# A change to a kernel

A Trainium2 kernel in Tile. Each change is traced through the code before it is run; then its result is given, and at the end why.

## The inputs

From the reference program:

~~~python
D_MODEL = 1024
BATCH = 1
SEQ = 512
DEPTH = 1
DEC_BATCH = 8
DEC_SEQ = 1
PAST_LEN = 4096
PAGE_SIZE = 128
N_RET_HEADS = 4
RET_DK = 256
RET_DV = 512
RET_QK = N_RET_HEADS * RET_DK
RET_V = N_RET_HEADS * RET_DV
CHUNK = 128
ROPE_BASE = 10000.0
CONV_CH = D_MODEL
CONV_WIDTH = 31
CONV_STATE = CONV_WIDTH - 1
D_FF = -(-(8 * D_MODEL) // (3 * 256)) * 256
EPS = 1e-6
SPLITS = [RET_QK, RET_QK, RET_V, RET_V, CONV_CH, CONV_CH, D_MODEL, D_MODEL]
D_IN = sum(SPLITS)
SPLIT_IDX = [int(v) for v in np.cumsum(SPLITS)[:-1]]
kernel_name = "retention_conformer_parallel_decoder_step"
_first_inputs = setup_inputs
_narrow_inputs = setup_inputs
~~~

The reference program's inputs, by name, type and shape:

~~~text
x_prompt: float32 [1, 512, 1024]
x_sample: float32 [8, 1, 1024]
c_prompt: float32 [1, 1024]
c_sample: float32 [8, 1024]
state_ret: float32 [1, 8, 4, 256, 512]
state_conv: float32 [1, 8, 30, 1024]
w_in: float32 [1, 1024, 10240]
w_ada: float32 [1, 1024, 6144]
b_ada: float32 [1, 6144]
g_pre1: float32 [1, 1024]
g_post1: float32 [1, 1024]
g_pre2: float32 [1, 1024]
g_post2: float32 [1, 1024]
conv_w: float32 [1, 31, 1024]
conv_b: float32 [1, 1024]
conv_ln_g: float32 [1, 1024]
conv_ln_b: float32 [1, 1024]
w_conv_out: float32 [1, 1024, 1024]
ret_gn_g: float32 [1, 2048]
w_ret_out: float32 [1, 2048, 1024]
w_out: float32 [1, 1024, 1024]
w_ffn_gate: float32 [1, 1024, 2816]
w_ffn_up: float32 [1, 1024, 2816]
w_ffn_down: float32 [1, 2816, 1024]
~~~

## The kernel

This version passes the check below. Parts that the changes do not touch are left out, as marked.

~~~python
from collections import deque
import numpy as np
import concourse.bass as bass
import concourse.tile as tile
from concourse import mybir
F32 = mybir.dt.float32
F32R = mybir.dt.float32r
I32 = mybir.dt.int32
AF = mybir.ActivationFunctionType
ALU = mybir.AluOpType
AX = mybir.AxisListType
PSUM = bass.MemoryType.PSUM
DRAM = bass.MemoryType.DRAM
P = 128
D = 1024
KT = 8
L = 512
NB = 8
T = L + NB
HT = T // 2
NH = 4
DK = 256
DV = 512
CW = 31
CS = CW - 1
DFF = 2816
NF = DFF // P
PAST = 4096
EPS = 1e-6
# ... lines 30 to 35 stand in the diff
V_CW = 120
V_GDEC = 368
V_COLS = 384
C_ONE = 128
C_SEL = 256
C_COLS = 265
def log_gamma():
    f = np.float32
    return np.log(f(1.0) - np.exp(np.linspace(np.log(f(1.0 / 32.0)), np.log(f(1.0 / 512.0)), NH, dtype=f)))
# ... lines 45 to 50 stand in the diff
    def __init__(self, k, src, shape, split=True):
        self.k, self.src, self.shape, self.want_split = k, src, list(shape), split
        self.raw = self.hi = self.lo = None
    def load(self):
        self.raw = self.k.t4(self.shape)
        self.k.nc.sync.dma_start(self.raw, self.src)
    def split(self):
        if self.want_split:
            self.hi, self.lo = self.k.split(self.raw, self.shape, late=self.k.late_w)
            self.raw = None
class Ctx:
    def __init__(self, tc, pools):
        self.tc, self.nc = tc, tc.nc
        self.big, self.mid, self.small, self.acc, self.ps, self.dram = pools
# ... lines 65 to 67 left out
        self.hq, self.lq = deque(), deque()
# ... lines 69 to 72 left out
    def t4(self, shape, dt=F32):
        return self._t(self.big, shape, dt, "T4")
    def t2(self, shape, dt=F32):
        return self._t(self.mid, shape, dt, "T2")
    def sm(self, shape, tag, dt=F32):
        return self._t(self.small, shape, dt, tag)
    def pacc(self):
        return self._t(self.acc, [P, 2, 512], F32, "acc")
    def pps(self):
        return self._t(self.ps, [P, 512], F32, "ps")
# ... lines 83 to 92 left out
    def add(self, out, a, b):
        self.tt(out, a, b, ALU.add)
    def sub(self, out, a, b):
        self.tt(out, a, b, ALU.subtract)
    def mul(self, out, a, b):
        self.tt(out, a, b, ALU.mult)
    def stt(self, out, a, s, b, op0, op1):
        self.dve(out, extra=40)
        self.nc.vector.scalar_tensor_tensor(out=out, in0=a, scalar=s, in1=b, op0=op0, op1=op1)
    def ts(self, out, a, s1, s2, op0, op1=None):
        self.dve(out, rate=1.92, extra=60)
        if op1 is None:
            self.nc.vector.tensor_scalar(out, a, s1, None, op0=op0)
        else:
            self.nc.vector.tensor_scalar(out, a, s1, s2, op0=op0, op1=op1)
    def act(self, out, a, func, bias=None, scale=None):
        kw = {}
        if bias is not None:
            kw["bias"] = bias
        if scale is not None:
            kw["scale"] = scale
        self.nc.scalar.activation(out, a, func, **kw)
    def copy(self, out, a):
        self.nc.scalar.copy(out, a)
    def split(self, raw, shape, tiles=None, late=None):
        if tiles is None:
            tiles = (self.t4(shape, F32R), self.t4(shape, F32R))
        hi, lo = tiles
        self.copy(hi, raw)
        if late is None:
            late = self.late
        late.append(lambda: self.sub(lo, raw, hi.bitcast(F32)))
        return hi, lo
# ... lines 126 to 128 left out
    def rsqrt(self, m, alloc):
        i1 = alloc(I32)
        self.ts(i1, m.bitcast(I32), 1, None, ALU.logical_shift_right)
        y = alloc(F32)
        self.ts(y.bitcast(I32), i1, -1.0, MAGIC, ALU.mult, ALU.add)
        a = alloc(F32)
        for _ in range(3):
            self.mul(a, y, y)
            self.stt(a, a, -0.5, m, ALU.mult, ALU.mult)
            self.stt(y, a, 1.5, y, ALU.add, ALU.mult)
        return y
    def rsqrt_tasks(self, q, ps_ap, n, out):
        b = {}
        def f0():
# ... lines 143 to 147 left out
            self.ts(y.bitcast(I32), i1, -1.0, MAGIC, ALU.mult, ALU.add)
            b["m"], b["y"], b["a"] = m, y, self.t2([P, n])
        def it(last):
            def f():
                m, y, a = b["m"], b["y"], b["a"]
                self.mul(a, y, y)
                self.stt(a, a, -0.5, m, ALU.mult, ALU.mult)
                self.stt(y, a, 1.5, y, ALU.add, ALU.mult)
                if last:
                    out["r"] = y
            return f
        self.task(q, 800, f0)
        for i in range(3):
            self.task(q, 1100, it(i == 2))
    def mm(self, out, w, x, start, stop):
        self.nc.tensor.matmul(out, lhsT=w, rhs=x, start=start, stop=stop)
    def task(self, q, cost, fn, tag=None):
        q.append((cost, fn, tag))
    def flush(self, q, tag):
        while any(t[2] == tag for t in q):
            q.popleft()[1]()
    def background(self):
        while True:
            q = self.hq if self.hq else self.lq
            if not q or self.dve_t + (0 if q is self.hq else q[0][0]) > self.pe_t:
# ... lines 173 to 175 left out
    def run(self, items, dma_ahead, split_ahead):
        pieces, first = [], {}
        for i, it in enumerate(items):
            for p in it.pieces:
                if p not in first:
                    first[p] = len(pieces)
                    pieces.append(p)
        loaded = done = 0
        tops = [max([first[p] for p in it.pieces], default=-1) + 1 for it in items]
# ... lines 185 to 191 stand in the diff
            fresh = done < tops[i]
            while done < min(len(pieces), want):
                pieces[done].split()
                done += 1
            if fresh:
                self.settle(self.late_w)
            if it.pre:
                it.pre()
                self.settle(self.late)
            it.pe()
            self.pe_t += it.cost
            self.background()
# ... lines 204 to 209 stand in the diff
            self.settle(self.late_w)
            self.settle(self.late)
def layer_body(tc, ins, outs):
    nc = tc.nc
    with tc.tile_pool(name="big", bufs=T4_BUFS) as big, tc.tile_pool(name="mid", bufs=T2_BUFS) as mid, \
            tc.tile_pool(name="small", bufs=1) as small, \
            tc.tile_pool(name="acc", bufs=2, space=PSUM) as acc, \
            tc.tile_pool(name="ps", bufs=4, space=PSUM) as ps, \
            tc.tile_pool(name="dram", bufs=1, space=DRAM) as dram, tc.manual_schedule():
        emit(Ctx(tc, (big, mid, small, acc, ps, dram)), ins, outs)
def halves(ap2d):
    return ap2d.rearrange("p (a b) -> p a b", a=2)
def emit(k, ins, outs):
    nc = k.nc
    mul, add, sub = k.mul, k.add, k.sub
    vec = k.sm([P, V_COLS], "vec")
    cst = k.sm([P, C_COLS], "cst")
    cT = k.sm([P, KT, 9], "cT")
    nc.scalar.dma_start(cT, ins["cT"])
    nc.gpsimd.dma_start(vec, ins["vec"])
    nc.gpsimd.dma_start(cst, ins["cst"])
    ident = cst[:, 0:P]
    ones = cst[:, C_ONE:C_ONE + P]
    sel = cst[:18, C_SEL:C_SEL + 9]
    mod = k.sm([P, 48, 9], "mod")
    X = []
    for p in range(4):
        x = k.t4([P, 2, T])
        nc.sync.dma_start(x, ins["xT"][:, 2 * p:2 * p + 2, :])
        X.append(x)
    cs32 = k.sm([P, KT, 9], "cs32")
    k.act(cs32, cT, AF.Silu)
    cs = k.sm([P, KT, 18], "cs", F32R)
    k.copy(cs[:, :, 0:9].bitcast(F32R), cs32)
    sub(cs[:, :, 9:18], cs32, cs[:, :, 0:9].bitcast(F32))
    def ada_src(blk, i):
        return ins["w_ada"][blk, i]
# ... lines 247 to 253 left out
        def post():
            o = blk * 4
            add(mod[:, o:o + 4, :], pe.t.rearrange("p (a b) -> p a b", b=16)[:, 0:4, 0:9],
                vec[:, V_BADA + o:V_BADA + o + 4].unsqueeze(2).to_broadcast([P, 4, 9]))
        return Item(pe, post, cost=1800)
    def ada_item(blk, native=False):
        pcs = [Piece(k, ada_src(blk, i), [P, 2, 512], split=not native) for i in range(4)]
        box = {}
        def post():
            e = k.t2([P, 512])
            n = 9 if native else 18
            k.copy(e[:n, :], box["ps"][:n, :])
            box["e"] = e
        def step(i):
            def pe():
                if i == 0:
                    box["ps"] = k.pps()
                t = box["ps"]
                pc = pcs[i]
                for c in range(2):
                    kt = 2 * i + c
                    if native:
                        k.mm(t[:9, :], cs32[:, kt, :], pc.raw[:, c, :], kt == 0, kt == KT - 1)
                    else:
                        k.mm(t[:18, :], cs[:, kt, :], pc.hi[:, c, :], kt == 0, False)
                        k.mm(t[:18, :], cs[:, kt, :], pc.lo[:, c, :], False, kt == KT - 1)
            return Item(pe, post if i == 3 else None, [pcs[i]], 1720 if native else 870)
        return [step(i) for i in range(4)] + [ada_finish(blk, lambda: box["e"], 9 if native else 18)]
    def fold(t, n, out=None):
        o = out if out is not None else k.t2([P, n])
        add(o, t[:, 0, :], t[:, 1, :])
        return o
    def rms_scale(ps_ap, n):
        m = k.t2([P, n])
        k.ts(m, ps_ap, 1.0 / D, EPS, ALU.mult, ALU.add)
        return k.rsqrt(m, lambda dt: k.t2([P, n], dt))
    box = {}
    def x_stats():
        sq = []
        for p in range(4):
            s = k.t4([P, 2, T])
            k.act(s, X[p], AF.Square)
# ... lines 296 to 299 left out
        box["sum"] = fold(sq[0], T)
    def col_sum_pe(src, dst, scale_cost=0):
        def pe():
            t = k.pacc()
            box[dst] = t
            for a in range(2):
                k.mm(t[:, a, :HT], ones, box[src][:, a * HT:(a + 1) * HT], True, True)
        return pe
    def x_stats_post():
# ... lines 309 to 345 stand in the diff
                    k.mm(t[:, a, :HT], wh, xh, kt == 0, False)
                    k.mm(t[:, a, :HT], wh, xl, False, False)
                for a in sides:
                    xh, _ = xin(S, kt, a)
                    k.mm(t[:, a, :HT], wl, xh, False, kt == n - 1)
        return pe
    def gemm(src, S, post, n=KT, sides=(0, 1), piece=None):
# ... lines 353 to 359 stand in the diff
        return t[:, :, :HT]
# ... lines 361 to 378 stand in the diff
            def f():
                mul(h2[i], h2[i], w[:, 15 * i:15 * i + 15].unsqueeze(3).to_broadcast([P, 15, KT, NB]))
            return f
        def rd(i):
            def f():
                k.dve(h2[i])
                nc.vector.tensor_reduce(out=scv if i == 0 else red, in_=h2[i].rearrange("p t k b -> p k b t"),
                                        op=ALU.add, axis=AX.X)
                if i == 1:
                    add(scv, scv, red)
                    add(scv, scv, vec[:, V_CB:V_CB + 8].unsqueeze(2).to_broadcast([P, KT, NB]))
            return f
# ... lines 391 to 397 stand in the diff
            return vec[:, c:c + 1]
        def first():
            conv[p] = k.t4([P, 2, T])
            c, g = conv[p], glu[p]
            for s in range(2):
                j = 2 * p + s
                k.ts(c[:, s, 0:L], g[:, s, 0:L], wcol(s, 0), vec[:, V_CB + j:V_CB + j + 1], ALU.mult, ALU.add)
                k.stt(c[:, s, L:T], g[:, s, L:T], wcol(s, 0), scv[:, j, :], ALU.mult, ALU.add)
        def tap(sh):
            def f():
                c, g = conv[p], glu[p]
                for s in range(2):
                    k.stt(c[:, s, sh:L], g[:, s, 0:L - sh], wcol(s, sh), c[:, s, sh:L], ALU.mult, ALU.add)
                if sh == CW - 1:
                    del glu[p]
            return f
# ... lines 414 to 419 stand in the diff
            k.act(halves(g), pv(t), AF.Sigmoid)
            box["sig"] = g
        def post_u(t, j=j):
            if j % 2 == 0:
# ... lines 424 to 440 stand in the diff
    retacc = {}
    hd = [dict() for _ in range(NH)]
    def head_kq(h):
        d = hd[h]
        res = []
        for nm, base in (("k", 8 + 2 * h), ("q", 2 * h)):
            def post0(t, nm=nm):
                raw = k.t4([P, 2, T])
                tb = k.t2([P, T])
                mul(halves(raw[:, 0, :]), pv(t), cos)
                mul(halves(tb), pv(t), sin)
                d[nm + "raw"], d[nm + "tb"] = raw, tb
            def post1(t, nm=nm):
                raw, tb = d[nm + "raw"], d[nm + "tb"]
                tcr = k.t2([P, T])
                mul(halves(tcr), pv(t), sin)
                mul(halves(raw[:, 1, :]), pv(t), cos)
                sub(raw[:, 0, :], raw[:, 0, :], tcr)
                add(raw[:, 1, :], raw[:, 1, :], tb)
                d[nm] = k.split(raw, [P, 2, T])
                if nm == "q":
                    pr = k.sm([P, 2, NB], "qkprod")
                    mul(pr, d["qraw"][:, :, L:T], d["kraw"][:, :, L:T])
                    qs = k.sm([P, NB], "qkp")
                    add(qs, pr[:, 0, :], pr[:, 1, :])
                    d["qkp"] = qs
            res.append(gemm(win(base), H, post0))
            res.append(gemm(win(base + 1), H, post1))
        return res
    def head_rows(h):
        d = hd[h]
        def pe():
            t, u = k.pps(), k.pps()
            d["rows_ps"], d["qk_ps"] = t, u
            for i, nm in enumerate(("qraw", "kraw")):
                for dt in range(2):
                    nc.tensor.transpose(t[:NB, i * DK + dt * P:i * DK + (dt + 1) * P], d[nm][:, dt, L:T], ident)
            k.mm(u[:, 0:NB], ones, d["qkp"], True, True)
        def post():
            r = k.t2([P, 512])
            k.copy(r[:NB, :], d["rows_ps"][:NB, :])
            nc.gpsimd.dma_start(qk_rows[h], r[:NB, :].rearrange("b (i d) -> b i d", i=2))
            q16 = k.sm([P, NB], "qk16")
            k.ts(q16, d["qk_ps"][:, 0:NB], 1.0 / 16.0, None, ALU.mult)
            d["qk16"] = q16
        return Item(pe, post, cost=900)
# ... lines 487 to 499 left out
            def f():
                if b + 2 < NB:
                    load(b + 2)
                for vt in range(4):
                    junk = k.t2([P, DK])
                    k.dve_t += 345
                    nc.vector.tensor_tensor_reduce(out=junk, in0=s0[b][:, vt, :], in1=d["qb", b // 4][:, b % 4, :],
                                                   op0=ALU.mult, op1=ALU.add, scale=1.0, scalar=0.0,
                                                   accum_out=d["y0"][:, vt, b:b + 1])
                del s0[b]
# ... lines 510 to 520 left out
    def sample_gn1(h):
# ... lines 522 to 533 left out
        def post():
            red = k.sm([P, NB], "sg_r")
            k.dve_t += 120
            nc.vector.tensor_reduce(out=red, in_=vb(d["sps"][:, 0:4 * NB].rearrange("p (v b) -> p v b", v=4)),
                                    op=ALU.add, axis=AX.X)
            k.stt(d["sy"], red.unsqueeze(1).to_broadcast([P, 4, NB]), -1.0 / DV, d["sy"], ALU.mult, ALU.add)
            sq = k.sm([P, 4, NB], "sg_t")
            mul(sq, d["sy"], d["sy"])
            d["ssq"] = sq
        return Item(pe, post, cost=430, pre=pre)
    def sample_gn2(h):
# ... lines 545 to 549 left out
        def post():
            red = k.sm([P, NB], "sg_r")
            k.dve_t += 120
            nc.vector.tensor_reduce(out=red, in_=vb(d["sps"][:, 0:4 * NB].rearrange("p (v b) -> p v b", v=4)),
                                    op=ALU.add, axis=AX.X)
            k.ts(red, red, 1.0 / DV, EPS, ALU.mult, ALU.add)
            cnt = [0]
            def al(dt):
                cnt[0] += 1
                return k.sm([P, NB], f"sg_n{cnt[0]}", dt)
            r = k.rsqrt(red, al)
            mul(d["sy"], d["sy"], r.unsqueeze(1).to_broadcast([P, 4, NB]))
            mul(d["sy"], d["sy"], vec[:, V_GN + 4 * h:V_GN + 4 * h + 4].unsqueeze(2).to_broadcast([P, 4, NB]))
        return Item(pe, post, cost=430)
    def head_v(h):
        d = hd[h]
        d["v"] = {}
        res = []
        for vt in range(4):
            def post(t, vt=vt):
                if vt % 2 == 0:
                    d["v"][vt // 2] = k.t4([P, 2, T])
                v = d["v"][vt // 2]
                k.copy(halves(v[:, vt % 2, :]), pv(t))
                k.copy(vsm[:, h, vt, :], v[:, vt % 2, L:T])
            res.append(gemm(win(16 + 4 * h + vt), H, post))
        return res
    def head_kt(h):
# ... lines 578 to 585 left out
        def post():
            hi, lo = k.t4([P, 4, DK], F32R), k.t4([P, 4, DK], F32R)
            for jt in range(4):
                src = d["kt_ps"][jt // 2][:, (jt % 2) * DK:(jt % 2 + 1) * DK]
                g = vec[:, V_GDEC + 4 * h + jt:V_GDEC + 4 * h + jt + 1]
                k.act(hi[:, jt, :], src, AF.Copy, scale=g)
                k.late.append(lambda jt=jt, src=src, g=g: k.stt(lo[:, jt, :], src, g, hi[:, jt, :].bitcast(F32),
                                                                ALU.mult, ALU.subtract))
            d["kd"] = (hi, lo)
        return Item(pe, post, cost=900)
    def head_scores(h):
        d = hd[h]
        d["P"] = {}
        res = []
# ... lines 600 to 602 left out
        for jt in range(4):
# ... lines 604 to 616 left out
            def post(jt=jt, o=o):
                n = L - jt * P
                if jt % 2 == 0:
                    d["P"][jt // 2] = (k.t4([P, 2, L], F32R), k.t4([P, 2, L], F32R))
                hi, lo = d["P"][jt // 2]
                r = k.t2([P, L])
                mul(r[:, :n], d["s_ps"][:, o:o + n], d["D"][:, :n])
                c = slice(jt * P, L)
                k.split(r[:, :n], None, (hi[:, jt % 2, c], lo[:, jt % 2, c]))
            res.append(Item(pe, post, cost=6 * (L - i0) * 0.42, pre=pre if jt == 0 else None))
        return res
    def head_vt(h):
        d = hd[h]
        d["V"] = {}
        res = []
        for jt in range(4):
# ... lines 633 to 638 left out
            def post(jt=jt):
                if jt % 2 == 0:
                    d["V"][jt // 2] = (k.t4([P, 2, DV], F32R), k.t4([P, 2, DV], F32R))
                hi, lo = d["V"][jt // 2]
                k.split(d["v_ps"], None, (hi[:, jt % 2, :], lo[:, jt % 2, :]))
            res.append(Item(pe, post, cost=440))
        return res
    def head_g(h):
        d = hd[h]
        d["g"] = {}
        res = []
        for vt in range(4):
            def post(t, vt=vt):
                if vt % 2 == 0:
                    d["g"][vt // 2] = k.t4([P, 2, T])
                k.act(halves(d["g"][vt // 2][:, vt % 2, :]), pv(t), AF.Silu)
            res.append(gemm(win(32 + 4 * h + vt), H, post))
        return res
    def head_y(h):
# ... lines 658 to 660 left out
        res = []
        mv = k.sm([P, 4, 2], "gn_mv")
        for it in range(4):
# ... lines 664 to 674 left out
            def post(it=it):
# ... lines 676 to 690 left out
                for i in range(4):
                    if i % 2 == 0:
                        d["y"][i // 2] = k.t4([P, 2, DV])
                    k.act(d["y"][i // 2][:, i % 2, :], d["y_ps"][i], AF.Identity, bias=nb[:, i:i + 1],
                          scale=r[:, i:i + 1])
# ... lines 696 to 711 left out
        def post():
            s = k.t4([P, 2, DV])
            k.copy(s, d["st_ps"])
            nc.gpsimd.dma_start(outs["ret_p"][h].rearrange("t p v -> p t v"), s)
        return Item(pe, post, cost=5200)
    def head_yt(h):
        d = hd[h]
        d["gated"] = []
        res = []
# ... lines 721 to 727 left out
            def post(vt=vt):
                g = d["g"][vt // 2]
                s = vt % 2
                gn = vec[:, V_GN + 4 * h + vt:V_GN + 4 * h + vt + 1]
                k.stt(g[:, s, 0:L], d["yt_ps"], gn, g[:, s, 0:L], ALU.mult, ALU.mult)
                mul(g[:, s, L:T], g[:, s, L:T], d["sy"][:, vt, :])
                if s == 1:
                    d["gated"].append(k.split(g, [P, 2, T]))
            res.append(Item(pe, post, cost=440))
        return res
    def head_out(h):
        d = hd[h]
        res = []
        for i in range(4):
            pc = Piece(k, ins["w_ret_out"][h, i], [P, 2, 4, P])
            for s in range(2):
                m = 2 * i + s
                holder = {}
                def pe(pc=pc, s=s, holder=holder):
                    gemm_pe(lambda kt: (pc.hi[:, s, kt, :], pc.lo[:, s, kt, :]), 4, d["gated"], holder)()
                def post(m=m, holder=holder):
                    if h == 0:
                        if m % 2 == 0:
                            retacc[m // 2] = k.t4([P, 2, T])
                        k.copy(halves(retacc[m // 2][:, m % 2, :]), pv(holder["t"]))
                    else:
                        r = halves(retacc[m // 2][:, m % 2, :])
                        add(r, pv(holder["t"]), r)
# ... lines 756 to 770 left out
        k.task(k.lq, 620, f3, tag=key)
    def ln_mean():
        def post():
# ... lines 774 to 776 left out
            for p in range(4):
                def f(p=p):
                    sub(conv[p], conv[p], m.unsqueeze(1).to_broadcast([P, 2, T]))
                    s = k.t4([P, 2, T])
                    k.act(s, conv[p], AF.Square)
                    sq[p] = s
# ... lines 783 to 787 left out
                if p:
                    k.task(k.lq, 1150, g)
            def fin():
                box["lnv"] = fold(sq[0], T)
            k.task(k.lq, 620, fin, tag="lnv")
        return Item(col_sum_pe("lns", "lm"), post, cost=870, pre=lambda: k.flush(k.lq, "lns"))
    CO = []
    def ln_var():
        def post():
            t = box["lv"]
            b = {}
            def f0():
                m = k.t2([P, T])
                k.ts(halves(m), pv(t), 1.0 / D, EPS, ALU.mult, ALU.add)
                b["r"] = k.rsqrt(m, lambda dt: k.t2([P, T], dt))
            f0()
            for p in range(4):
                def f(p=p):
                    c = conv[p]
                    mul(c, c, b["r"].unsqueeze(1).to_broadcast([P, 2, T]))
                    for s in range(2):
                        kt = 2 * p + s
                        k.act(c[:, s, :], c[:, s, :], AF.Silu, bias=vec[:, V_LNB + kt:V_LNB + kt + 1],
                              scale=vec[:, V_LNG + kt:V_LNG + kt + 1])
                def g(p=p):
                    CO.append(k.split(conv[p], [P, 2, T]))
                    del conv[p]
                k.task(k.lq, 1150, f)
                k.task(k.lq, 1150, g, tag="co" if p == 3 else None)
        return Item(col_sum_pe("lnv", "lv"), post, cost=870, pre=lambda: k.flush(k.lq, "lnv"))
    def interleave(*seqs):
        out = []
        for grp in zip(*seqs):
            for g in grp:
                out += g if isinstance(g, list) else [g]
        return out
    for h in range(NH):
# ... lines 825 to 841 stand in the diff
        box2 = {}
        def go():
            s0, kb = box2["s0"], box["kb", h, b // 4]
            kv = k.t4([P, 4, DK])
            for vt in range(4):
                k.act(kv[:, vt, :], kb[:, b % 4, :], AF.Copy, scale=vsm[:, h, vt, b:b + 1])
            def fin():
                k.stt(s0, s0, GAMMA[h], kv, ALU.mult, ALU.add)
                nc.gpsimd.dma_start(outs["ret_s"][h, b], s0)
            k.late.append(fin)
        def load():
            if b % 4 == 0:
                box["kb", h, b // 4] = bcast_rows(h, 1, b // 4)
            box2["s0"] = k.t4([P, 4, DK])
            nc.gpsimd.dma_start(box2["s0"], ins["sret"][h, b])
# ... lines 857 to 859 left out
    def with_states(seq, limit, step=1):
        out = []
        start = ns[0]
        def state_item(i):
# ... lines 864 to 871 left out
            return Item(pe)
        for n, it in enumerate(seq):
            out.append(it)
            if n % step == 0 and ns[0] < limit:
                out.append(state_item(ns[0]))
                ns[0] += 1
        return out
    sgr = {}
    def gr_item(j):
        def post(t):
            if j % 2 == 0:
                sgr[j // 2] = k.t4([P, 2, T])
            k.act(halves(sgr[j // 2][:, j % 2, :]), pv(t), AF.Sigmoid)
# ... lines 885 to 891 stand in the diff
    for j in range(KT):
        def post_c(t, j=j):
            g = k.t2([P, T])
            k.act(halves(g), pv(t), AF.Sigmoid)
            box["sgc"] = g
        def post_o(t, j=j):
            p, s = j // 2, j % 2
            mc = k.t2([P, T])
            mul(halves(mc), pv(t), halves(box["sgc"]))
            r = retacc[p][:, s, :]
            mul(r, r, sgr[p][:, s, :])
            add(r, r, mc)
            if s == 1:
                MG.append(k.split(retacc[p], [P, 2, T]))
                del retacc[p], sgr[p]
        merge.append(gemm(win(72 + j), H, post_c))
        it = gemm(ins["w_conv_out"][j], CO, post_o)
        if j == 0:
            it.pre = lambda: k.flush(k.lq, "co")
        merge.append(it)
    fill = deque(it for b in range(4, 10) for it in ada2[b])
    def filled(seq, n):
        out = []
        for it in seq:
            out.append(it)
            if it.pieces:
# ... lines 918 to 920 left out
        return out
    items += filled(seq, 1)
    items += with_states(filled(merge, 1), 12, 3)
    items += fill
    fill.clear()
    MX = {}
    XR = []
    run2 = {}
    GT = k.sm([P, KT, 9], "GT")
# ... lines 930 to 953 stand in the diff
            x = k.t4([P, 2, T])
            nc.gpsimd.dma_start(x, ins["xT"][:, 2 * p:2 * p + 2, :])
            XR.append(x)
    def sum_pe(key, a):
# ... lines 958 to 973 stand in the diff
            src = box["sp"]
# ... lines 975 to 990 stand in the diff
            src = box["sp"]
            b = {}
            def pair(p):
                def f():
                    t = k.t2([P, 2, HT])
                    mul(t, side(XR[p], a), b["r"].unsqueeze(1).to_broadcast([P, 2, HT]))
                    n = HT if a == 0 else L - HT
                    for s in range(2):
                        kt = 2 * p + s
                        k.act(t[:, s, :n], t[:, s, :n], AF.Identity, bias=mod[:, 24 + kt, 0:1],
                              scale=AM2[:, kt, 0:1])
                        if a == 1:
                            mul(t[:, s, n:], t[:, s, n:], AM2[:, kt, 1:9])
                            add(t[:, s, n:], t[:, s, n:], mod[:, 24 + kt, 1:9])
                    if a == 0:
                        H2.append((k.t4([P, 2, T], F32R), k.t4([P, 2, T], F32R)))
                    hi, lo = H2[p]
                    k.split(t, None, (side(hi, a), side(lo, a)))
                return f
            k.rsqrt_tasks(k.hq, src[:, :HT], HT, b)
            for p in range(4):
                k.task(k.hq, 1300, pair(p), tag=f"pre2_{a}" if p == 3 else None)
        return post
    def gains():
        mul(GT, mod[:, 16:24, :], vec[:, V_POST1:V_POST1 + 8].unsqueeze(2).to_broadcast([P, KT, 9]))
        scale_of(AM2, V_PRE2, 32)
# ... lines 1017 to 1023 stand in the diff
    for j in range(KT):
        items.append(wout(j, (0,)))
    wb = [wout(j, (1,)) for j in range(KT)]
    items += wb[:1]
    items.append(Item(sum_pe("mix", 0), post1(0), cost=220))
    items += wb[1:7]
    items.append(Item(sum_pe("x1", 0), pre2(0), cost=220, pre=hflush("post1_0")))
    items += wb[7:]
    items += ada2[10]
    items.append(Item(sum_pe("mix", 1), post1(1), cost=220))
    ACT = {}
    NLAG = 4
    def ffn(f, sides, pcs):
        def post_g(t):
            g = k.t2([P, T])
            if len(sides) == 2:
                k.act(halves(g), pv(t), AF.Silu)
            else:
                k.act(side(g, sides[0]), t[:, sides[0], :HT], AF.Silu)
            box["sg"] = g
        def post_u(t):
            p, s = f // 2, f % 2
            if p not in ACT:
                ACT[p] = (k.t4([P, 2, T], F32R), k.t4([P, 2, T], F32R))
            hi, lo = ACT[p]
            g = box["sg"]
            if len(sides) == 2:
                mul(halves(g), pv(t), halves(g))
                k.split(g, None, (hi[:, s, :], lo[:, s, :]))
            else:
                a = sides[0]
                mul(side(g, a), t[:, a, :HT], side(g, a))
                k.split(side(g, a), None, (side(hi[:, s, :], a), side(lo[:, s, :], a)))
        return [gemm(None, H2, post_g, sides=sides, piece=pcs[0]),
                gemm(None, H2, post_u, sides=sides, piece=pcs[1])]
    fpc = [(Piece(k, ins["w_gate"][f], [P, KT, P]), Piece(k, ins["w_up"][f], [P, KT, P])) for f in range(NF)]
    for f in range(NLAG):
# ... lines 1061 to 1065 left out
            items += ada2[11]
        if f == 1:
            items.append(Item(sum_pe("x1", 1), pre2(1), cost=220, pre=hflush("post1_1")))
    for f in range(NLAG):
        its = ffn(f, (1,), fpc[f])
        if f == 0:
            its[0].pre = hflush("pre2_1")
        items += its
    items += with_states([it for f in range(NLAG, NF) for it in ffn(f, (0, 1), fpc[f])], len(us))
# ... lines 1075 to 1081 stand in the diff
                if c == 0:
                    holder["t"] = k.pacc()
                t = holder["t"]
                for i in range(pc.shape[1]):
                    kt = 8 * c + i
                    for a in sides:
                        xh, xl = xin(ACT, kt, a)
                        k.mm(t[:, a, :HT], pc.hi[:, i, :], xh, kt == 0, False)
                        k.mm(t[:, a, :HT], pc.hi[:, i, :], xl, False, False)
                    for a in sides:
                        k.mm(t[:, a, :HT], pc.lo[:, i, :], xin(ACT, kt, a)[0], False, kt == NF - 1)
            res.append(Item(pe, (lambda: post(holder["t"])) if c == len(pcs) - 1 else None, [pc],
                            pc.shape[1] * 3 * 111 * len(sides)))
        return res
# ... lines 1096 to 1113 stand in the diff
    for m in range(KT - 2):
        items += down(m, (0, 1), dp[m])
    items += down(6, (0,), dp[6])
    items += down(7, (0,), dp[7])
    items += down(6, (1,), dp[6])
# ... lines 1119 to 1125 stand in the diff
             "w_out", "w_gate", "w_up", "w_down"]
_OUT_SHAPES = {
    "yT": (P, KT, T),
    "ret_p": (NH, 2, P, DV),
    "ret_s": (NH, NB, P, 4, DK),
    "conv_p": (P, KT, CS),
    "conv_s": (P, CS, KT, NB),
}
def _layouts(i):
    f = np.float32
    a = {n: np.asarray(v) for n, v in i.items()}
    xcat = np.concatenate([a["x_prompt"].reshape(L, D), a["x_sample"].reshape(NB, D)], 0)
    ccat = np.concatenate([a["c_prompt"].reshape(1, D), a["c_sample"].reshape(NB, D)], 0)
    def fm(m):
        return m.reshape(-1, KT, P).transpose(2, 1, 0)
# ... lines 1141 to 1147 left out
    gdec = np.stack([np.exp(lg[h] * (f(L - 1) - (jt * P + n))) for h in range(NH) for jt in range(4)], 1).astype(f)
    cw = a["conv_w"][0].T.reshape(KT, P, CW).transpose(1, 0, 2).reshape(P, KT * CW)
    vec = np.concatenate([col(a[nm][0]) for nm in ("g_pre1", "g_post1", "g_pre2", "g_post2", "conv_b", "conv_ln_g",
# ... lines 1151 to 1157 left out
    pos = np.concatenate([np.arange(L), np.full(NB, PAST)]).astype(f)
    ang = inv[:, None] * pos[None, :]
    rope = np.stack([np.cos(ang), np.sin(ang)], 1).astype(f)
    df = np.arange(L)[None, :] - np.arange(P)[:, None]
# ... lines 1162 to 1188 left out
def kernel(**inputs):
# ... lines 1190 to 1194 left out
    ins = {n: nc.dram_tensor(n, v.shape, mybir.dt.from_np(v.dtype), kind="ExternalInput").ap()
           for n, v in arrays.items()}
    outs = {n: nc.dram_tensor(n, s, F32, kind="ExternalOutput").ap() for n, s in _OUT_SHAPES.items()}
# ... lines 1198 to 1201 left out
~~~

## The check

Each version is built for the chip and then run in the instruction-level simulator with its race detector on. The run must end, and the outputs must be finite and agree with the reference within bounds. A version can fail by a data race, a semaphore race, a deadlock, NaN or inf, wrong values, a read of memory that it has not written, or a refusal by the build. The simulator fills memory that was never written with NaN and refuses most reads of bytes that still belong to an earlier tile. Tile gives a tile its slot at its first write; tiles of one tag take their slots in the order in which the code first writes them, while other ready work may be reordered; a deadlock over slots is found when the kernel is built.

## Change 1, to the kernel above

~~~diff
--- before.py
+++ after.py
@@ -30,6 +30,8 @@
 MAGIC = float(0x5F3759DF)
 T4_BUFS = 44
 T2_BUFS = 7
+DMA_AHEAD = 2
+SPLIT_AHEAD = 8000.0
 V_PRE1, V_POST1, V_PRE2, V_POST2, V_CB, V_LNG, V_LNB = (8 * i for i in range(7))
 V_GN = 56
 V_BADA = 72
@@ -45,6 +47,7 @@
 LOG_GAMMA = log_gamma()
 GAMMA = [float(np.exp(np.float32(v))) for v in LOG_GAMMA]
 class Item:
+    after = None
     def __init__(self, pe, post=None, pieces=(), cost=0.0, pre=None):
         self.pe, self.post, self.pieces, self.cost, self.pre = pe, post, list(pieces), cost, pre
 class Piece:
@@ -185,7 +188,13 @@
         top = 0
         for i, it in enumerate(items):
             top = max(top, tops[i])
-            want = max(top + split_ahead, max(tops[i:i + 2]))
+            want = max(top, max(tops[i:i + 2]))
+            t, j = 0.0, i + 1
+            while j < len(items) and t < split_ahead:
+                if tops[j]:
+                    want = max(want, min(tops[j], top + 3))
+                t += items[j].cost
+                j += 1
             while loaded < min(len(pieces), want + dma_ahead):
                 pieces[loaded].load()
                 loaded += 1
@@ -204,6 +213,8 @@
             if it.post:
                 self.dve_t = max(self.dve_t, self.pe_t)
                 it.post()
+            if it.after:
+                it.after()
             self.dve_t = max(self.dve_t, self.pe_t - 2000.0)
             if self.late and not self.late_w and self.lq:
                 self.lq.popleft()[1]()
@@ -309,37 +320,47 @@
         t = box["xs"]
         m = k.t2([P, T])
         k.ts(halves(m), t[:, :, :HT], 1.0 / D, EPS, ALU.mult, ALU.add)
-        r = k.rsqrt(m, lambda dt: k.t2([P, T], dt))
-        for p in range(4):
-            mul(X[p], X[p], r.unsqueeze(1).to_broadcast([P, 2, T]))
+        box["r"] = k.rsqrt(m, lambda dt: k.t2([P, T], dt))
     AM = k.sm([P, KT, 9], "AM")
     def scale_of(dst, gcol, mcol):
         g = vec[:, gcol:gcol + 8].unsqueeze(2).to_broadcast([P, KT, 9])
         k.stt(dst, mod[:, mcol:mcol + 8, :], 1.0, g, ALU.add, ALU.mult)
     H = []
-    def make_h():
+    def scale_x():
         scale_of(AM, V_PRE1, 8)
+        r = box["r"]
         for p in range(4):
+            xs = X[p][:, :, L:T]
+            mul(xs, xs, AM[:, 2 * p:2 * p + 2, 1:9])
             for s in range(2):
-                kt = 2 * p + s
-                xs = X[p][:, s, L:T]
-                mul(xs, xs, AM[:, kt, 1:9])
-                add(xs, xs, mod[:, kt, 1:9])
-                if s == 0:
-                    k.act(X[p][:, s, 0:L], X[p][:, s, 0:L], AF.Identity, bias=mod[:, kt, 0:1], scale=AM[:, kt, 0:1])
-                else:
-                    k.ts(X[p][:, s, 0:L], X[p][:, s, 0:L], AM[:, kt, 0:1], mod[:, kt, 0:1], ALU.mult, ALU.add)
-            H.append(k.split(X[p], [P, 2, T]))
-        X.clear()
+                k.stt(X[p][:, s, 0:L], X[p][:, s, 0:L], AM[:, 2 * p + s, 0:1], r[:, 0:L], ALU.mult, ALU.mult)
+            mul(xs, xs, r[:, L:T].unsqueeze(1).to_broadcast([P, 2, NB]))
+    def shift_x(ps):
+        def f():
+            for p in ps:
+                x = X[p]
+                hi, lo = k.t4([P, 2, T], F32R), k.t4([P, 2, T], F32R)
+                kt = 2 * p
+                add(x[:, :, L:T], x[:, :, L:T], mod[:, kt:kt + 2, 1:9])
+                for s in range(2):
+                    k.act(hi[:, s, 0:L], x[:, s, 0:L], AF.Identity, bias=mod[:, kt + s, 0:1])
+                k.copy(hi[:, :, L:T], x[:, :, L:T])
+                for s in range(2):
+                    k.stt(lo[:, s, 0:L], x[:, s, 0:L], mod[:, kt + s, 0:1], hi[:, s, 0:L].bitcast(F32), ALU.add,
+                          ALU.subtract)
+                sub(lo[:, :, L:T], x[:, :, L:T], hi[:, :, L:T].bitcast(F32))
+                H.append((hi, lo))
+        return f
     def xin(S, kt, a):
         hi, lo = S[kt // 2]
         c = slice(a * HT, (a + 1) * HT)
         return hi[:, kt % 2, c], lo[:, kt % 2, c]
-    def gemm_pe(wsrc, n, S, holder, sides=(0, 1)):
+    def gemm_pe(wsrc, n, S, holder, sides=(0, 1), lo=0, hi=None):
         def pe():
-            t = k.pacc()
-            holder["t"] = t
-            for kt in range(n):
+            if lo == 0:
+                holder["t"] = k.pacc()
+            t = holder["t"]
+            for kt in range(lo, n if hi is None else hi):
                 wh, wl = wsrc(kt)
                 for a in sides:
                     xh, xl = xin(S, kt, a)
@@ -353,7 +374,11 @@
         pc = piece or Piece(k, src, [P, n, P])
         holder = {}
         pe = gemm_pe(lambda kt: (pc.hi[:, kt, :], pc.lo[:, kt, :]), n, S, holder, sides)
-        return Item(pe, lambda: post(holder["t"]), [pc], n * 3 * 111 * len(sides))
+        it = Item(pe, lambda: post(holder["t"]), [pc], n * 3 * 111 * len(sides))
+        it.parts = lambda c: [Item(gemm_pe(lambda kt: (pc.hi[:, kt, :], pc.lo[:, kt, :]), n, S, holder, sides, a, b),
+                                   it.post if b == n else None, [pc], (b - a) * 3 * 111 * len(sides))
+                              for a, b in ((0, c), (c, n))]
+        return it
     def win(col):
         return ins["w_in"][col]
     def pv(t):
@@ -361,18 +386,17 @@
     items = []
     ada = {b: ada_item(b, native=True) for b in range(4)}
     ada2 = {b: ada_item(b, native=b >= 10) for b in range(4, 12)}
-    seq = ada[2][:4] + [Item(col_sum_pe("sum", "xs"), x_stats_post, cost=870)] + ada[3][:1] + ada[2][4:] + ada[3][1:4]
-    seq += ada[0][:1] + ada[3][4:] + ada[0][1:4] + ada[1][:1] + ada[0][4:] + ada[1][1:]
+    ada[3][4].after = scale_x
+    ada[0][4].after = shift_x((0, 1))
+    ada[1][4].after = shift_x((2, 3))
     x_stats()
-    items += seq
-    items.append(Item(make_h, None, cost=0))
     scv = k.sm([P, KT, NB], "scv")
     glu = {}
     conv = {}
     def conv_state():
         h2 = [k.t4([P, 15, KT, NB]) for _ in range(2)]
         for i in range(2):
-            nc.gpsimd.dma_start(h2[i], ins["sconv"][:, 15 * i:15 * i + 15])
+            nc.sync.dma_start(h2[i], ins["sconv"][:, 15 * i:15 * i + 15])
         w = vec[:, V_CW:V_CW + KT * CW].rearrange("p (k t) -> p t k", t=CW)
         red = k.sm([P, KT, NB], "cred")
         def go(i):
@@ -391,7 +415,7 @@
         for i in range(2):
             k.task(k.lq, 1100, go(i))
             k.task(k.lq, 1100, rd(i))
-        nc.gpsimd.dma_start(outs["conv_s"][:, 0:CS - 1], ins["sconv"][:, 1:CS])
+        nc.sync.dma_start(outs["conv_s"][:, 0:CS - 1], ins["sconv"][:, 1:CS])
     def conv_pair(p):
         def wcol(s, sh):
             c = V_CW + (2 * p + s) * CW + CS - sh
@@ -414,6 +438,7 @@
         k.task(k.lq, 1300, first)
         for sh in range(1, CW):
             k.task(k.lq, 1300, tap(sh), tag="conv" if sh == CW - 1 else None)
+    csn = k.t4([P, 2, T])
     for j in range(KT):
         def post_a(t, j=j):
             g = k.t2([P, T])
@@ -424,17 +449,22 @@
                 glu[j // 2] = k.t4([P, 2, T])
             g = glu[j // 2]
             mul(halves(g[:, j % 2, :]), pv(t), halves(box["sig"]))
-            if j == 0:
+            if j == 1:
                 conv_state()
             if j % 2:
                 conv_pair(j // 2)
+            if j == 5:
+                nc.sync.dma_start(csn, ins["rope"])
                 p = j // 2
                 nc.gpsimd.dma_start(outs["conv_p"][:, 2 * p:2 * p + 2, :], g[:, :, L - CS:L])
                 nc.gpsimd.dma_start(outs["conv_s"][:, CS - 1, 2 * p:2 * p + 2, :], g[:, :, L:T])
-        items.append(gemm(win(56 + j), H, post_a))
-        items.append(gemm(win(48 + j), H, post_u))
-    csn = k.t4([P, 2, T])
-    nc.gpsimd.dma_start(csn, ins["rope"])
+        ga, gu = gemm(win(56 + j), H, post_a), gemm(win(48 + j), H, post_u)
+        if j == 0:
+            a, u = ga.parts(4), gu.parts(4)
+            items += ada[2][:4] + [Item(col_sum_pe("sum", "xs"), x_stats_post, cost=870)] + ada[3][:2] + ada[2][4:]
+            items += ada[3][2:4] + ada[0][:1] + ada[3][4:] + ada[0][1:] + [a[0], u[0]] + ada[1] + [a[1], u[1]]
+        else:
+            items += [ga, gu]
     cos, sin = halves(csn[:, 0, :]), halves(csn[:, 1, :])
     qk_rows = [k._t(k.dram, [NB, 2, DK], F32, f"rows{h}") for h in range(NH)]
     vsm = k.sm([P, NH, 4, NB], "vsm")
@@ -825,17 +855,17 @@
         kq, vs, gs = head_kq(h), head_v(h), head_g(h)
         y0a, y0b = sample_y0(h)
         if h == 0:
-            items += kq + vs[:1] + [head_rows(h), y0a] + vs[1:] + [y0b]
+            items += kq + vs[:1] + [head_rows(h), y0a] + vs[1:3] + [y0b] + vs[3:]
         else:
             yt, ro = head_yt(h - 1), head_out(h - 1)
-            items += [kq[0], sample_gn2(h - 1), kq[1], kq[2], yt[0], yt[1], kq[3], yt[2], yt[3], vs[0]]
+            items += [kq[0], sample_gn1(h - 1), kq[1], kq[2], sample_gn2(h - 1), kq[3], yt[0], yt[1], vs[0], yt[2],
+                      yt[3]]
             items += [head_rows(h), y0a, vs[1]] + ro[:2] + [vs[2]] + ro[2:4] + [y0b, vs[3]]
             items += ro[4:]
         sc, vt = head_scores(h), head_vt(h)
         if h == 2:
             items.append(Item(lambda: ln_sums("lns")))
         items += [head_kt(h), sc[0], sc[1], gs[0], sc[2], sc[3], gs[1], vt[0], vt[1], gs[2], vt[2], vt[3], gs[3]]
-        items.append(sample_gn1(h))
         items += head_y(h)
         items.append(head_state(h))
     def state_unit(h, b):
@@ -885,7 +915,7 @@
         return gemm(win(64 + j), H, post)
     gr = [gr_item(j) for j in range(KT)]
     yt, ro = head_yt(3), head_out(3)
-    seq = [gr[0], sample_gn2(3), gr[1], yt[0], yt[1], gr[2], yt[2], yt[3], gr[3], ln_mean(), gr[4], gr[5]]
+    seq = [gr[0], sample_gn1(3), gr[1], gr[2], sample_gn2(3), gr[3], yt[0], yt[1], gr[4], yt[2], yt[3], ln_mean(), gr[5]]
     seq += ro[:4] + [ln_var()] + ro[4:] + gr[6:]
     MG = []
     merge = []
@@ -930,24 +960,25 @@
     AM2 = k.sm([P, KT, 9], "AM2")
     def side(ap, a):
         return ap[..., a * HT:(a + 1) * HT]
-    def sum_sq(key, src, a):
-        s = k.t2([P, HT])
-        k.act(s, src, AF.Square)
-        if (key, a) in run2:
-            add(run2[key, a], run2[key, a], s)
-        else:
-            run2[key, a] = s
-    def proj_post(store, key, m, sides):
+    def sq_pair(key, src, a, p, s=None):
+        if s in (None, 0):
+            run2[key, a, p] = k.t2([P, 2, HT])
+        q = run2[key, a, p]
+        k.act(q if s is None else q[:, s, :], src, AF.Square)
+        if s in (None, 1) and 0 < p < 3:
+            add(run2[key, a, 0], run2[key, a, 0], run2.pop((key, a, p)))
+    def proj_post(store, key, m, sides, gain):
         def post(t):
             if m % 2 == 0 and m // 2 not in store:
                 store[m // 2] = k.t4([P, 2, T])
             dst = store[m // 2][:, m % 2, :]
-            if len(sides) == 2:
-                k.copy(halves(dst), pv(t))
-            else:
-                k.copy(side(dst, sides[0]), t[:, sides[0], :HT])
             for a in sides:
-                sum_sq(key, side(dst, a), a)
+                n = HT if a == 0 else L - HT
+                o, q = side(dst, a), t[:, a, :HT]
+                k.act(o[:, :n], q[:, :n], AF.Copy, scale=gain[:, m, 0:1])
+                sq_pair(key, q, a, m // 2, m % 2)
+                if a == 1:
+                    mul(o[:, n:], q[:, n:], gain[:, m, 1:9])
         return post
     def load_x():
         for p in range(4):
@@ -958,16 +989,11 @@
         def pe():
             t = k.pps()
             box["sp"] = t
-            k.mm(t[:, :HT], ones, run2.pop((key, a)), True, True)
+            for i, p in enumerate((0, 3)):
+                q = run2.pop((key, a, p))
+                for s in range(2):
+                    k.mm(t[:, :HT], ones, q[:, s, :], i + s == 0, i + s == 2)
         return pe
-    def apply_gain(dst, t, gain, res, kt, a):
-        if a == 0:
-            k.stt(dst, t, gain[:, kt, 0:1], res, ALU.mult, ALU.add)
-        else:
-            n = L - HT
-            k.stt(dst[:, :n], t[:, :n], gain[:, kt, 0:1], res[:, :n], ALU.mult, ALU.add)
-            mul(t[:, n:], t[:, n:], gain[:, kt, 1:9])
-            add(dst[:, n:], t[:, n:], res[:, n:])
     H2 = []
     def post1(a):
         def post():
@@ -975,16 +1001,14 @@
             b = {}
             def pair(p):
                 def f():
-                    t = side(MX[p], a)
+                    t, x = side(MX[p], a), side(XR[p], a)
                     mul(t, t, b["r"].unsqueeze(1).to_broadcast([P, 2, HT]))
-                    for s in range(2):
-                        apply_gain(side(XR[p][:, s, :], a), t[:, s, :], GT, side(XR[p][:, s, :], a), 2 * p + s, a)
-                    for s in range(2):
-                        sum_sq("x1", side(XR[p][:, s, :], a), a)
+                    add(x, x, t)
+                    sq_pair("x1", x, a, p)
                 return f
             k.rsqrt_tasks(k.hq, src[:, :HT], HT, b)
             for p in range(4):
-                k.task(k.hq, 2200, pair(p), tag=f"post1_{a}" if p == 3 else None)
+                k.task(k.hq, 2000, pair(p), tag=f"post1_{a}" if p == 3 else None)
         return post
     def pre2(a):
         def post():
@@ -1017,7 +1041,7 @@
     load_it = Item(load_x, gains)
     wpc = [Piece(k, ins["w_out"][j], [P, KT, P]) for j in range(KT)]
     def wout(j, sides):
-        return gemm(None, MG, proj_post(MX, "mix", j, sides), sides=sides, piece=wpc[j])
+        return gemm(None, MG, proj_post(MX, "mix", j, sides, GT), sides=sides, piece=wpc[j])
     def hflush(tag):
         return lambda: k.flush(k.hq, tag)
     items.append(load_it)
@@ -1075,7 +1099,7 @@
     Y = {}
     def down(m, sides, pcs):
         holder = {}
-        post = proj_post(Y, "y", m, sides)
+        post = proj_post(Y, "y", m, sides, GT2)
         res = []
         for c, pc in enumerate(pcs):
             def pe(c=c, pc=pc):
@@ -1096,18 +1120,17 @@
     def down_pieces(m):
         return [Piece(k, ins["w_down"][m][:, 8 * i:min(NF, 8 * i + 8), :], [P, min(8, NF - 8 * i), P])
                 for i in range(3)]
+    GT2 = k.sm([P, KT, 9], "GT2")
     def gains2():
-        mul(GT, mod[:, 40:48, :], vec[:, V_POST2:V_POST2 + 8].unsqueeze(2).to_broadcast([P, KT, 9]))
+        mul(GT2, mod[:, 40:48, :], vec[:, V_POST2:V_POST2 + 8].unsqueeze(2).to_broadcast([P, KT, 9]))
     def final(a):
         def post():
             r = rms_scale(box["sp"][:, :HT], HT)
             for p in range(4):
-                t = side(Y[p], a)
+                t, x = side(Y[p], a), side(XR[p], a)
                 mul(t, t, r.unsqueeze(1).to_broadcast([P, 2, HT]))
-                for s in range(2):
-                    x = side(XR[p][:, s, :], a)
-                    apply_gain(x, t[:, s, :], GT, x, 2 * p + s, a)
-                nc.sync.dma_start(outs["yT"][:, 2 * p:2 * p + 2, a * HT:(a + 1) * HT], side(XR[p], a))
+                add(x, x, t)
+                nc.sync.dma_start(outs["yT"][:, 2 * p:2 * p + 2, a * HT:(a + 1) * HT], x)
         return post
     dp = [down_pieces(m) for m in range(KT)]
     items.append(Item(gains2))
@@ -1119,7 +1142,7 @@
     items.append(Item(sum_pe("y", 0), final(0), cost=220))
     items += down(7, (1,), dp[7])
     items.append(Item(sum_pe("y", 1), final(1), cost=220))
-    k.run(items, 2, 2)
+    k.run(items, DMA_AHEAD, SPLIT_AHEAD)
     while k.lq:
         k.lq.popleft()[1]()
 _IN_ORDER = ["xT", "cT", "vec", "cst", "w_ada", "w_in", "rope", "decay", "sconv", "sret", "w_ret_out", "w_conv_out",
~~~

### Trace

1. Inventory in diff order.
 - Constants `DMA_AHEAD = 2` and `SPLIT_AHEAD = 8000.0`; `Item.after = None`.
 - `run`: a new `want` by cost window, and `it.after()` following `it.post()`.
 - Input norm: `x_stats_post` keeps `box["r"]` (T2); `make_h` becomes `scale_x` and `shift_x` (T4 pairs, F32R).
 - `gemm_pe` gains `lo, hi`; `gemm` gains `parts` (tag acc).
 - The ada/gemm order changes; the `sconv` loads move from the gpsimd to the sync queue; `conv_state` is called at j == 1; `csn` is loaded at j == 5; the `conv_p`/`conv_s` stores stand next to that new line.
 - `sample_gn1` and `sample_gn2` move (pool `small`).
 - `sq_pair` replaces `sum_sq` (T2 `[P, 2, HT]`); `proj_post` applies the gain; `sum_pe` makes four matmuls in one ps bank; `GT2` is new, `[P, 8, 9]`.

2. Run loop. For item i, `want = max(top, max(tops[i:i + 2]))`, then raised to at most `top + 3`. Does each item still find its own pieces split? `tops[i]` is within `tops[i:i + 2]`, so `done` reaches it, and `loaded` is at least `want` first. `late_w` is settled when `fresh`. If a piece was split ahead in an earlier iteration, `fresh` is false; the lo writes then depend on an earlier settle, and the tail prints `self.settle(self.late_w)` every iteration. Nothing wrong is visible.

3. Input scale. Is `box["r"]` present in `scale_x`? The stats item precedes `ada[3][4]`, whose `after` is `scale_x`. The order is ada[2][:4], stats, ada[3][:2], ada[2][4:], ada[3][2:4], ada[0][:1], ada[3][4]. Blocks 2 and 3 fill mod columns 8..15, which `scale_of(AM, V_PRE1, 8)` reads. Both finishes have run by then, since `after` follows `post`.
 Values: the prompt gets x*AM*r, and the samples get x*AM[:,1:9] and then r[:, L:T]. The shapes are [P,2,8] against [P,2,8]. This agrees with the old order of products.

4. Shift. `shift_x((0, 1))` hangs on ada[0][4], whose block 0 gives mod 0..3; pairs 0 and 1 read kt 0..3. `shift_x((2, 3))` hangs on ada[1][4], giving mod 4..7. In each pair, hi is x+shift rounded and lo is (x+shift) minus hi; the samples add the shift first, then copy and subtract. All T columns of hi and lo are written. `H` is appended in the order 0,1,2,3.
 The first gemm's halves: `a[0], u[0]` use kt 0..3, hence H[0] and H[1], and stand after ada[0][1:]. `a[1], u[1]` use kt 4..7 and stand after all of ada[1]. Every read follows its writer.

5. Do the split gemms exhaust acc (2 slots)? `a[0]` takes one tile and `u[0]` the second. The ada items use `k.pps()` for their products. `a[1]` has `lo` = 4, so it reuses `holder["t"]` and posts, then `u[1]` likewise. The stats tile was read by its post earlier. Start is at kt == 0 and stop at kt == 7, in each acc half. Two `a` sides of one tile: `[P, 2, 512]` fp32 puts each side in its own 2 KiB bank, so one side's `first_mm` leaves the other's bits alone, which matches the Trainium skill's PSUM page on zero regions. Closed.

6. conv hunk, with indentation read closely. Before: under `if j % 2:` stand `conv_pair(j // 2)`, `p = j // 2`, the `outs["conv_p"]` store and the `outs["conv_s"][:, CS - 1, ...]` store, so they ran for j = 1, 3, 5, 7. After, the new line `if j == 5:` comes between `conv_pair(j // 2)` and `p = j // 2`, at the depth of `if j % 2:`. The kept lines, deeper by one level, now belong to `if j == 5:`.
 By hand:
 - j = 0: neither branch.
 - j = 1: `conv_state()` and `conv_pair(0)`; no store.
 - j = 3: `conv_pair(1)`; no store.
 - j = 5: `conv_pair(2)`, the rope load, then p = 2 and the stores to `conv_p[:, 4:6, :]` and `conv_s[:, 29, 4:6, :]`.
 - j = 7: `conv_pair(3)`; no store.

7. Does any other line write the missing parts? `conv_state` writes `outs["conv_s"][:, 0:CS - 1]`, rows 0..28 only, so row 29 is not covered. No printed line names `outs["conv_p"]` elsewhere. `outs` are `ExternalOutput` DRAM tensors of shape (P, 8, 30) and (P, 30, 8, 8). So `conv_p[:, 0:4]`, `conv_p[:, 6:8]` and row 29 of `conv_s` for the same k are never written. Memory never written is NaN in this simulator, and these bytes are outputs compared at the end; no instruction reads them inside the kernel.

8. Remaining places. `csn`: its tile is named before the loop and first written by the j == 5 DMA; `cos` and `sin` are read in head 0's posts, all after. Its slot is taken at that write, so naming it early holds nothing.
 `conv_state` at j == 1 comes before `conv_pair(0)`, so `scv` is queued ahead of `first`, which reads it. Closed.

9. `sample_gn1(h-1)` stands after kq[0] and before `y0a` of head h, so single-buffered small tiles of head h-1 (`qk16`, made again in `head_rows(h)`) are read before they are renewed. `sample_gn2` precedes the yt posts that read `d["sy"]`. The interiors are partly left out.

10. Sums of squares. For m = 0..7: p = 0 stays, p = 1 and 2 fold into pair 0 at s = 1, and p = 3 stays. `sum_pe` reads pairs 0 and 3, with start at `i + s == 0` and stop at `i + s == 2`, meaning only (0,0) and (1,1). Four terms accumulate.
 T2 holds 7 slots. At `final(0)` the live set is y,1,0 and y,1,3 plus m, i1, y, a: six. Around post1(0) it is about the mix pair 0, one transient mix pair, r, x1 pair 0 and one transient x1 pair. No cycle appears.

11. Gain. `GT` is written by the post of `load_it` before the first `wout`; `GT2` is written by `Item(gains2)` before `down`. Squares are taken from the ungained PSUM value, so the norm keeps its meaning. `AF.Copy` with a [P,1] scale is already used for `kd`. The 252/8 split of side 1 covers 260 columns.

12. Weighing. Numerics, order and PSUM use hold where printed. A slot deadlock in T4 under the new look-ahead cannot be totalled, because allocations are left out; it is only possible. The lost stores of steps 6 and 7 occur on every schedule: the run should end with NaN in three quarters of `conv_p` and of the last row of `conv_s`. The forecast is non-finite outputs.

Verdict before the run: it produces NaN or inf (chance of passing: 3 in 100).

### Result

The version produced NaN or inf.

~~~text
output 0 (1, 512, 1024): relative error 1.858e-06 (under 2e-2 is asked for); farthest at (0, 275, 246): 10.207341194152832 for 10.207414627075195
output 1 (8, 1, 1024): relative error 2.126e-06 (under 2e-2 is asked for); farthest at (6, 0, 877): 7.4545135498046875 for 7.4544358253479
output 2 (1, 1, 4, 256, 512): relative error 7.021e-07 (under 2e-2 is asked for); farthest at (0, 0, 3, 255, 182): -101.24888610839844 for -101.25080871582031
output 3 (1, 8, 4, 256, 512): relative error 6.666e-07 (under 2e-2 is asked for); farthest at (0, 0, 1, 76, 203): 321.7969055175781 for 321.79736328125
output 4 (1, 1, 30, 1024): relative error nan (under 2e-2 is asked for); farthest at (0, 0, 0, 0): nan for 0.17634297907352448; 23040 of 30720 elements are not finite
output 5 (1, 8, 30, 1024): relative error nan (under 2e-2 is asked for); farthest at (0, 0, 29, 0): nan for 0.7056286334991455; 6144 of 245760 elements are not finite
~~~

## Trying a fix

Steps 6 and 7 found this. Only pair 2 is stored, so 6 of 8 channel tiles, 768 channels, stay unwritten: 30 * 768 = 23040 in output 4, and 8 * 768 = 6144 in output 5's row 29.

~~~diff
--- before.py
+++ after.py
@@ -452,8 +452,8 @@
             if j == 1:
                 conv_state()
+            if j == 5:
+                nc.sync.dma_start(csn, ins["rope"])
             if j % 2:
                 conv_pair(j // 2)
-            if j == 5:
-                nc.sync.dma_start(csn, ins["rope"])
                 p = j // 2
                 nc.gpsimd.dma_start(outs["conv_p"][:, 2 * p:2 * p + 2, :], g[:, :, L - CS:L])
~~~

Both stores return under `if j % 2:`, so j = 1, 3, 5 and 7 cover all four pairs, while the rope load stays at j == 5. No tile is added. The three restored pairs of stores hold their `glu` tiles until read, as in the kernel before the change; a slot deadlock from that is the small remaining risk. The other four outputs already agree, so a pass is expected. Chance of passing: 95 in 100.

The patched version passed the check.

The pass confirms that the stores back under `if j % 2:` supply every missing slice, and that the restored stores cause no slot deadlock in this build; the patched version was not run on a chip. This cures the fault and gives up nothing of the change. The rope load stays at j == 5. Placing its own `if j == 5:` block after the two stores would be another place to mend.

## Why change 1 failed

The deciding rule is Python's block nesting: a line belongs to the nearest block header above it that is indented less, so an inserted header, here an `if` line, can take over a body that the diff shows as unchanged. Before the change, `p = j // 2` and the two stores stood directly under `if j % 2:`. The NaN fill belongs to the simulator; a chip would also leave those output bytes unwritten, so its results would be wrong.

The trace in hindsight. Step 6 decided it, by running j = 0, 1, 3, 5, 7 by hand; step 7 closed the other possible writers, and step 12 forecast the share that was lost.

False in step 3: "This agrees with the old order of products". The old code multiplied x by r in `x_stats_post` and by AM afterwards in `make_h`. The new code multiplies by AM first and by r second, so the product is the same up to rounding but the order is not.

Incomplete in step 5: the ada items do use `k.pps()` for their products, but `ada_finish` also reads `pe.t` with lines left out, so its pool is not printed and the step did not show the room in acc; the run, which reached its end, settles it.

The count of six in step 10 is one too many: in `rsqrt`, `i1` is last read when `y` is first written, before `a` is first written, so five T2 tiles are live at once. The step's finding of no cycle stands.

Steps 2, 9 and 10 rested partly on left-out lines. Outputs 0 to 3 of the failing run agree with the reference, which bears out the split norm, the gains and the square sums. That run reached its end, which settles the T4 deadlock doubt of step 12, and the patched version passes as well.

To carry over. When a diff inserts a block header, such as an `if` line, above kept, deeper-indented lines, check which block those lines now belong to, and run the loop index by hand to see that every slice of each output is still stored.
